# A change to a kernel

A Trainium2 kernel in raw Bass. Each change is traced through the code before it is run; then its result is given, and at the end why.

## The inputs

From the reference program:

~~~python
D_MODEL = 1024
BATCH = 1
SEQ = 256
DEPTH = 1
LRU_WIDTH = 1024
LRU_BLOCKS = 16
LRU_BLOCK_W = LRU_WIDTH // LRU_BLOCKS
CONV_WIDTH = 4
LRU_C = 8.0
HEAD_DIM = 64
N_Q_HEADS = 16
N_KV_HEADS = 4
Q_PER_KV = N_Q_HEADS // N_KV_HEADS
ATTN_WIDTH = N_Q_HEADS * HEAD_DIM
KV_WIDTH = N_KV_HEADS * HEAD_DIM
WINDOW = 128
BLOCK = 128
ROPE_THETA = 10000.0
D_FF = 2816
MACARON_SCALE = 0.5
NORM_EPS = 1e-6
MASK_VALUE = -1e30
IN_WIDTH = 2 * LRU_WIDTH + ATTN_WIDTH + 2 * KV_WIDTH + 2 * D_MODEL
IN_SPLITS = (
    LRU_WIDTH,
    2 * LRU_WIDTH,
    2 * LRU_WIDTH + ATTN_WIDTH,
    2 * LRU_WIDTH + ATTN_WIDTH + KV_WIDTH,
    2 * LRU_WIDTH + ATTN_WIDTH + 2 * KV_WIDTH,
    2 * LRU_WIDTH + ATTN_WIDTH + 2 * KV_WIDTH + D_MODEL,
)
DEPTH_2 = 2
CONV_WIDTH_2 = 512
CONV_GROUPS = 8
CONV_K = 3
MLA_HEADS = 8
MLA_Q_LORA = 256
MLA_KV_LORA = 128
MLA_NOPE = 64
MLA_ROPE = 32
MLA_V = 64
MLA_QK = MLA_NOPE + MLA_ROPE
DIL_PATTERNS = ((128, 1), (512, 4), (2048, 16))
DIL_HEADS = 8
def setup_inputs(seed=0):
    out = dict(first_inputs(seed))
    for name, value in second_inputs(seed + 1).items():
        if name != "x":
            out[name + "_2"] = value
    return out
def setup_inputs(seed=0):
    import zlib
    import numpy as np
    out = dict(_drawn_inputs(seed))
    spreads = {}
    factors = {'lru_b_a': 8.0,
     'lru_b_x': 8.0,
     'attn_sinks': 2.697,
     'ffn2_post_g': 3.133,
     'norm_g_2': 4.304,
     'b_gate_2': 4.319,
     'conv_b_2': 25.754,
     'q_a_norm_g_2': 8.0,
     'kv_a_norm_g_2': 8.0,
     'mla_q_norm_g_2': 8.0,
     'mla_k_norm_g_2': 8.0,
     'dil_q_norm_g_2': 30.447,
     'dil_k_norm_g_2': 30.14}
    for name, (base, spread) in spreads.items():
        noise = np.random.default_rng([zlib.crc32(name.encode()), seed]).standard_normal(out[name].shape)
        drawn = base * np.exp(spread * noise) if base else spread * noise
        out[name] = jnp.asarray(drawn.astype(out[name].dtype))
    for name, factor in factors.items():
        out[name] = (out[name] * factor).astype(out[name].dtype)
    return out
~~~

## The kernel

This version passes the check below. Parts that the changes do not touch are left out, as marked.

~~~python
import math
from contextlib import ExitStack
import concourse.bass as bass
import numpy as np
from concourse import mybir
F32 = mybir.dt.float32
F32R = mybir.dt.float32r
ALU = mybir.AluOpType
ACT = mybir.ActivationFunctionType
AX = mybir.AxisListType
P = 128
SEQ = 256
TOK = SEQ // P
D = 1024
KD = D // P
# ... lines 16 to 27 left out
HEAD = 64
HALF = HEAD // 2
# ... lines 30 to 33 left out
MLA_HEADS = 8
NOPE = 64
ROPE2 = 32
QK = NOPE + ROPE2
# ... lines 38 to 54 left out
LAYER_CHUNKS = 22
# ... lines 56 to 68 left out
        at, after = layer_at(layer), layer_at(layer + 1)
# ... lines 70 to 87 left out
C_MASK1 = C_GAIN + KD
# ... lines 89 to 94 left out
B_CONVB, B_BA, B_BX, B_LAM, B_SINK = 56, 64, 72, 80, 88
# ... lines 96 to 98 left out
L_GCOL = L_GK + ROPE2
# ... lines 100 to 132 left out
def block_program(nc, x, weights, consts, params1, gains, lru_w, layer_params, gate_bias, out):
    ctx = ExitStack()
    with ctx:
# ... lines 136 to 142 left out
        x_hi = sb("x_hi", [P, KD, SEQ], F32R, ROW)
        x_lo = sb("x_lo", [P, KD, SEQ], F32R, ROW)
        y1_hi = sb("y1_hi", [P, KD, SEQ], F32R, ROW)
        y1_lo = sb("y1_lo", [P, KD, SEQ], F32R, ROW)
        y2_hi = sb("y2_hi", [P, KD, SEQ], F32R, ROW)
        y2_lo = sb("y2_lo", [P, KD, SEQ], F32R, ROW)
        res = sb("res", [P, TOK, D])
        norm = sb("norm", [P, TOK, D])
# ... lines 151 to 163 left out
        first_gain = cst[:, C_GAIN:C_GAIN + KD]
# ... lines 165 to 171 left out
        arena = sb("arena", [P, ARENA])
        tail_at = -(-(arena_at + 4 * FFN_TAIL) // ROW) * ROW
        tail_hi = nc.alloc_sbuf_tensor_at("tail_hi", [P, TAIL_SLOTS, TILE], F32R, offset=tail_at)
        tail_lo = nc.alloc_sbuf_tensor_at("tail_lo", [P, TAIL_SLOTS, TILE], F32R, offset=tail_at + 4 * TAIL_SLOTS * TILE)
        def view(at, *shape):
            n = int(np.prod(shape))
            assert at + n <= ARENA, (at, shape)
            flat = arena[:, at:at + n]
            if len(shape) == 1:
                return flat
            names = "abcd"[:len(shape)]
            return flat.rearrange(f"p ({' '.join(names)}) -> p {' '.join(names)}",
# ... lines 184 to 190 stand in the diff
        soft = view(2176, 6, KD)
        sink_exp = view(2224, TOK * Q_HEADS)
        kv_tok = view(2304, TOK, 512)
        q_t = view(3328, KD, SEQ)
        k_t = view(5376, KV_HEADS // 2, SEQ)
        gate_t = view(5888, 2, TOK, D)
        xb = view(9984, KD, XB_W)
        xc = view(12064, KD, SEQ)
        lru_a = view(14112, KD, SEQ)
        lru_i = view(16160, KD, SEQ)
        lru_e = view(18208, KD, SEQ)
        q_tok = view(14112, TOK, D)
        lru_tl = view(9984, KD, SEQ)
        gelu = norm[:, :, :].rearrange("p t (f s) -> p (t f) s", s=SEQ)
        merged1 = view(18208, TOK, D)
# ... lines 206 to 214 left out
        ga_t = view(11520, 3, TOK, D)
# ... lines 216 to 222 left out
        merged2 = view(17664, TOK, D)
        merge_tmp2 = view(17664 + 2048, TOK, 512)
        ff_b = view(11008, TOK, FF_STEP)
        pre_rows = [None, view(3328, D), view(2304, D), view(5888, D), view(9472, D)]
# ... lines 227 to 250 left out
        def pair(fill):
            return psum[:, 2 * (fill % 2):2 * (fill % 2) + 2, :]
# ... lines 253 to 256 left out
        def second_half(fill):
            return pair(fill).rearrange("p b n -> p (b n)")
# ... lines 259 to 261 left out
        def head_bank(e):
            bank, f0, tok = HEAD_BANKS[e]
            return (psum[:, bank, :].rearrange("p (f q) -> p f q", q=P),
                    (slice(None), slice(f0, f0 + 4), slice(tok * P, (tok + 1) * P)))
# ... lines 266 to 322 left out
        lru_loaded = sem("lru_loaded")
# ... lines 324 to 327 left out
        ri_ready = sem("ri_ready")
# ... lines 329 to 368 left out
        (F_KV, F_Q0, F_Q1, F_XB0, F_XB1, F_GATE0, F_GATE1, F_R0, F_I0, F_GL0, F_R1, F_I1, F_GL1, F_GA0,
# ... lines 370 to 372 left out
        def freed(fill, layer=None):
            fills = FILLS1 if layer is None else FILLS2
            who = fills[fill]
            n = fills[:fill + 1].count(who)
            if layer is None:
                return FREED[who], n
            return FREED[who], At(FILLS1.count(who) + n, layer, FILLS2.count(who))
# ... lines 380 to 385 left out
        def _(sp):
# ... lines 387 to 396 left out
            for h in range(2):
                part = slice(512 * h, 512 * (h + 1))
                sp.wait_ge(x_ready, done + 2 + h)
                sp.dma_start(out[P:2 * P, part], res[:, 1, part]).then_inc(x_stored, 16)
            sp.wait_ge(x_stored, 16 * 3)
        @block.gpsimd
        def _(pool):
# ... lines 404 to 426 left out
            def pre_root(n, tok):
                pool.wait_ge(squares_ready, TOK * n + tok + 1)
                inverse_root(tok, 1, D, rstd_ready)
                pool.wait_ge(rstd_ready, TOK * n + tok + 1)
            def post_root(n, tok):
                pool.wait_ge(post_squares, TOK * n + tok + 1)
                inverse_root(2 + tok, 1, D, post_rstd, (0.5, 1.0, 0.5)[n])
# ... lines 434 to 443 left out
            for l in range(LAYERS):
# ... lines 445 to 447 left out
                def dil(j):
                    pool.wait_ge(dil_sums, At(j + 1, l, 6))
                    inverse_root(8 + 16 * (j % 2), 16, HEAD, dil_rstd)
# ... lines 451 to 463 left out
        def _(act):
# ... lines 465 to 485 left out
            def post_square(n, tok, last):
# ... lines 487 to 490 left out
                act.activation(norm[:, tok, :], wide(4 + 2 * tok, D), ACT.Square,
# ... lines 492 to 498 left out
            def first_copy(tok, ks):
                for k in ks:
                    if k % 4 == 0:
                        act.wait_ge(norm_turned, 2 * tok + k // 4 + 1)
                    ins = act.activation(x_hi[:, k, tok * P:(tok + 1) * P],
                                         first_turned(tok, k), ACT.Copy,
                                         scale=first_gain[:, k:k + 1])
# ... lines 506 to 509 left out
            def bank_copies(dst, f0, src, scale, done):
                for b in range(2):
                    act.activation(dst[:, f0 + 2 * b:f0 + 2 * b + 2, :].rearrange("p f s -> p (f s)"),
                                   src[:, 512 * b:512 * (b + 1)], ACT.Copy, scale=scale).then_inc(done, 1)
# ... lines 514 to 517 left out
            def swish(f, i, tok, base):
# ... lines 519 to 527 left out
                act.activation(ff_t[:, tok, :], psum[:, gate_bank(i, tok), 0:FF_STEP], ACT.Tanh,
                               scale=ff_scale[:, tok:tok + 1]).then_inc(swish_tanh, 1)
            def hidden_copy(f, i, toks):
                act.wait_ge(hidden_turned, hidden_count(f, i, toks))
                cols = slice(toks[0] * P, (toks[-1] + 1) * P)
# ... lines 533 to 535 left out
            def block1_scales():
                act.wait_ge(params_loaded, 16)
                act.wait_ge(small_loaded, 16)
                step.link(act.activation(soft[:, 0, :], par[:, B_LAM:B_LAM + KD], ACT.Abs))
                act.activation(soft[:, 1, :], soft[:, 0, :], ACT.Exp, scale=-1.0).then_inc(abs_exp, 1)
# ... lines 541 to 612 left out
            def exps(u, rows):
                act.wait_ge(max_ready, u)
                for n, (lo, hi, col) in enumerate(rows):
                    ins = act.activation(probs[:, lo:hi], probs[:, lo:hi], ACT.Exp,
                                         bias=scores_max[:, n:n + 1], accum_out=scores_sum[:, col:col + 1])
# ... lines 618 to 623 left out
            act.dma_start(cst[:, 0:C_MASK1], consts[:, 0:C_MASK1]).then_inc(ident_loaded, 16)
            act.wait_ge(power_set, 1)
            act.activation(scores_max[:, 0:1], power[:, 0:1], ACT.Tanh)
            act.wait_ge(ident_loaded, 16)
            first_copy(0, range(0, 4))
            refill(0, 1)
            refill(0, 1)
            first_copy(0, range(4, 8))
            refill(0, 1)
            refill(0, 1)
            pre_square(0, 0)
            first_copy(1, range(8))
# ... lines 636 to 642 stand in the diff
            act.activation(kv_tok, pair(F_KV), ACT.Copy).then_inc(act_freed, 1)
            for q in range(4, 8):
                refill(MIX_AT + q)
            rows1 = [[(j * P * (qt + 1), (j + 1) * P * (qt + 1), qt * Q_HEADS + min(heads) + j)
                      for j in range(len(heads))] for qt, heads in UNITS1]
            def scale_probs(u):
                act.wait_ge(sums_inverted, u - UNITS1_BY_DVE + 1)
                for lo, hi, col in rows1[u]:
                    ins = act.activation(probs[:, lo:hi], probs[:, lo:hi], ACT.Copy, scale=sum_recip[:, col:col + 1])
                ins.then_inc(probs_scaled, 1)
            def heads_copy(e):
                v, part = head_bank(e)
                act.wait_ge(values_ready, (1, 2, 4, 6)[e])
                act.activation(y2_hi[part], v, ACT.Copy).then_inc(heads_hi, 1)
            def sink_part(u):
                qt, heads = UNITS1[u]
# ... lines 659 to 674 stand in the diff
                ins.then_inc(tl_ready, 1)
            def decay(half):
                act.wait_ge(tl_ready, half + 1)
                for f in range(4 * half, 4 * half + 4):
                    ins = act.activation(lru_a[:, f, :], lru_a[:, f, :], ACT.Exp, scale=c4[:, f:f + 1],
                                         bias=c4[:, f:f + 1])
                ins.then_inc(decay_ready, 1)
            for c in range(2, MIX_CHUNKS - 2):
                t = At(MIX_AT + 4 * c)
                u = c - 6
                if c == 5:
                    act.wait_ge(qk_turned, 1)
                    act.activation(q_t[:, 0:4, :].rearrange("p a s -> p (a s)"), wide(4, 1024), ACT.Copy,
                                   scale=HEAD ** -0.5).then_inc(q_copied, 1)
                if 0 <= u - 1 < len(UNITS1):
                    probs_copy(At(u))
                if c == 7:
                    chunk_done(t)
                    act.activation(gelu[:, 4:8, :], pair(F_GATE1).rearrange("p b (f s) -> p (b f) s", s=SEQ), ACT.Copy
                                   ).then_inc(act_freed, 1)
                    tanh_part(0, 0)
# ... lines 696 to 698 left out
                if c in (2, 3):
                    h = c - 2
                    act.activation(q_tok[:, :, h * 512:(h + 1) * 512], pair(F_Q0 + h), ACT.Copy).then_inc(act_freed, 1)
                if c in (4, 5):
                    h = c - 4
                    act.activation(xb[:, 4 * h:4 * h + 4, CONV1 - 1:XB_W],
                                   pair(F_XB0 + h).rearrange("p b (f s) -> p (b f) s", s=SEQ), ACT.Copy
                                   ).then_inc(act_freed, 1)
                    act.wait_ge(edge_cleared, 1)
                    act.wait_ge(*freed(F_XB0 + h))
                    for f in range(4 * h, 4 * h + 4):
                        ins = act.activation(xc[:, f, :], xb[:, f, 0:SEQ], ACT.Identity,
                                             scale=par[:, B_CONVW + f:B_CONVW + f + 1],
                                             bias=par[:, B_CONVB + f:B_CONVB + f + 1])
                    ins.then_inc(conv_begun, 1)
                if c == 6:
                    act.activation(gelu[:, 0:4, :], pair(F_GATE0).rearrange("p b (f s) -> p (b f) s", s=SEQ), ACT.Copy
                                   ).then_inc(act_freed, 1)
                if c == 7:
                    tanh_part(0, 1)
                    act.wait_ge(*freed(F_GATE1))
                    act.activation(lru_e.rearrange("p f s -> p (f s)"), gelu.rearrange("p f s -> p (f s)"), ACT.Square
                                   ).then_inc(gelu_squared, 1)
                if 8 <= c <= 11:
                    j = c - 8
                    act.activation(gate_t[:, j // 2, :, (j % 2) * 512:(j % 2 + 1) * 512],
                                   pair((F_GL0, F_GL1, F_GA0, F_GA1)[j]), ACT.Tanh, scale=0.5).then_inc(act_freed, 1)
# ... lines 726 to 728 left out
                if c == 8:
                    tanh_part(1, 0)
                    tanh_part(1, 1)
                    heads_copy(0)
                    act.wait_ge(gelu_arg, 2)
                    act.activation(lru_e.rearrange("p f s -> p (f s)"), lru_e.rearrange("p f s -> p (f s)"),
                                   ACT.Tanh, scale=GELU_C * GELU_A).then_inc(gelu_tanh, 1)
                if c == 9:
                    act.wait_ge(decay_ready, 2)
                    act.wait_ge(gelu_ready, 2)
                    act.activation(lru_e.rearrange("p f s -> p (f s)"), lru_a.rearrange("p f s -> p (f s)"),
# ... lines 740 to 759 left out
                if c == 9:
                    act.wait_ge(sqrt_arg, 1)
                    flat = lru_e.rearrange("p f s -> p (f s)")
                    act.activation(flat, flat, ACT.Sqrt, scale=0.25).then_inc(sqrt_done, 1)
# ... lines 764 to 788 left out
            for l in range(LAYERS):
# ... lines 790 to 796 left out
                rows_mla = [[(j * P * (qt + 1), (j + 1) * P * (qt + 1), qt * MLA_HEADS + h)
                             for j, h in enumerate(heads)] for qt, heads in UNITS_MLA]
                rows_dil = [[(j * 512, (j + 1) * 512, qt * DIL_HEADS + h) for j, h in enumerate(heads)]
# ... lines 800 to 802 left out
                def dil_evict(j):
# ... lines 804 to 808 left out
                    act.activation(z, pair(fill_of(1 + j)), ACT.Copy).then_inc(act_freed, 1)
                def dil_square(j):
# ... lines 811 to 813 left out
                    act.wait_ge(*freed(fill_of(1 + j), l))
                    act.activation(probs[:, :].rearrange("p (t n) -> p t n", t=TOK), z, ACT.Square
                                   ).then_inc(dil_squares, 1)
                def dil_copy(j):
                    act.wait_ge(dil_turned, At(j + 1, l, 6))
                    dst, g = (dil_q, j) if j < 3 else (dil_k, j - 3)
                    gain = lp[:, (L_DQ, L_DK)[j // 3] + g:(L_DQ, L_DK)[j // 3] + g + 1]
                    turned = wide(4, 1024)
                    for f in range(4):
                        ins = act.activation(grouped(dst[:, 4 * g + f, :]), strided(turned[:, f * SEQ:(f + 1) * SEQ]),
                                             ACT.Copy, scale=gain)
                    ins.then_inc(dil_copied, 1)
                for c in range(1, LAYER_CHUNKS + 2):
# ... lines 827 to 834 left out
                    if c == 3:
# ... lines 836 to 840 left out
                        act.activation(mla_v.rearrange("p t (h n) -> p (t h) n", n=HEAD), up[:, :, NOPE:P],
# ... lines 842 to 844 left out
                    if c == 1:
                        z = norm[:, 0, :].rearrange("p (t n) -> p t n", t=TOK)
                        for n, (lo, hi) in enumerate(((0, 256), (256, 384))):
                            for tok in range(TOK):
                                ins = act.activation(z[:, tok, lo:hi], pair(0)[:, tok, lo:hi], ACT.Square,
# ... lines 850 to 852 left out
                        act.activation(z[:, :, 0:416], pair(0)[:, :, 0:416], ACT.Copy).then_inc(act_freed, 1)
# ... lines 854 to 861 left out
                    if 8 <= c <= 10:
                        act.activation(dil_v[:, c - 8, :, :], pair(fill_of(c - 1)), ACT.Copy).then_inc(act_freed, 1)
                    if c in (11, 12):
                        z = norm[:, c - 11, :].rearrange("p (t n) -> p t n", t=TOK)
                        act.activation(z, pair(fill_of(c - 1)), ACT.Tanh, scale=0.5).then_inc(silu_tanh, 1)
                    if c == 13:
                        act.wait_ge(values_ready, At(UB + 3, l, UNITS_LAYER))
                        act.activation(a_c, pair(fill_of(c - 1)).rearrange("p b (f s) -> p (b f) s", s=SEQ), ACT.Copy
                                       ).then_inc(act_freed, 1)
                    if c == 16:
                        act.activation(a_z, pair(fill_of(c - 1)).rearrange("p b (f s) -> p (b f) s", s=SEQ), ACT.Tanh,
                                       scale=0.5).then_inc(silu_tanh, 1)
                    if c == 9:
                        act.dma_start(ga_t[:, :, 0, :], gate_bias[l, :, :].rearrange("p (m n) -> p m n", n=D)
                                      ).then_inc(bias_loaded, 16)
                    if 17 <= c <= 22:
                        i = c - 17
                        pre = ga_t[:, i // 2, :, (i % 2) * 512:(i % 2 + 1) * 512]
                        act.wait_ge(*freed(fill_of(c - 1), l))
                        act.activation(pre, pre, ACT.Tanh, scale=0.5).then_inc(gate_squashed, 1)
# ... lines 882 to 884 left out
                    if c == 2:
                        act.wait_ge(lora_turned, At(1, l, 1))
                        for k in range(3):
                            gain = lp[:, L_QA + k:L_QA + k + 1]
                            act.activation(y2_hi[:, 4 + k, :], wide(4, 1024)[:, k * SEQ:(k + 1) * SEQ], ACT.Copy,
                                           scale=gain).then_inc(lora_hi, 1)
# ... lines 891 to 895 left out
                    if c == 8:
                        for r in range(2):
                            act.wait_ge(mla_turned, At(r + 1, l, 4))
                            act.activation(mla_t[0:QK, 4 * r:4 * r + 4, :].rearrange("p h s -> p (h s)"),
                                           wide((6, 4)[r % 2], 1024)[0:QK, :], ACT.Copy,
                                           scale=lp[0:QK, L_GCOL + r // 2:L_GCOL + r // 2 + 1]
# ... lines 902 to 906 left out
                    if c == 8:
                        for r in range(2, 4):
                            act.wait_ge(mla_turned, At(r + 1, l, 4))
                            act.activation(mla_t[0:QK, 4 * r:4 * r + 4, :].rearrange("p h s -> p (h s)"),
                                           wide((6, 4)[r % 2], 1024)[0:QK, :], ACT.Copy,
                                           scale=lp[0:QK, L_GCOL + r // 2:L_GCOL + r // 2 + 1]
# ... lines 913 to 928 left out
                    if c == 17:
                        act.wait_ge(ya_ready, At(1, l, 1))
                        act.activation(y1_hi[:, 0:4, :], a_z, ACT.Copy, scale=0.5).then_inc(ya_hi, 1)
# ... lines 932 to 957 left out
        def _(dve):
# ... lines 959 to 970 left out
            def rest(out_, in_, scale, hi):
                return dve.scalar_tensor_tensor(out_, in_, scale, hi.bitcast(F32), ALU.mult, ALU.subtract)
            def bank_rests(lo, hi, f0, src, scale, copied, n, done):
                for b in range(2):
                    fs = slice(f0 + 2 * b, f0 + 2 * b + 2)
                    dve.wait_ge(copied, (n + (b + 1)))
                    rest(lo[:, fs, :].rearrange("p f s -> p (f s)"), src[:, 512 * b:512 * (b + 1)], scale,
                         hi[:, fs, :].rearrange("p f s -> p (f s)")).then_inc(done, 1)
            def post_scale(n, tok):
                dve.wait_ge(gain_loaded, 16 * (n + 1))
                dve.wait_ge(post_squares, TOK * n + tok + 1)
                step.link(dve.tensor_tensor(norm[:, tok, :], wide(4 + 2 * tok, D), gain_row, ALU.mult))
# ... lines 983 to 995 left out
            def x_rest(n, tok):
                for b in range(2):
                    part = (slice(None), slice(4 * b, 4 * b + 4), slice(tok * P, (tok + 1) * P))
                    dve.wait_ge(norm_hi, norm_count(n, tok, b))
                    dve.tensor_tensor(x_lo[part], psum[:, 4 + 2 * tok + b, :].rearrange("p (k s) -> p k s", s=P),
                                      x_hi[part].bitcast(F32), ALU.subtract).then_inc(norm_lo, 1)
            def first_rest(tok, ks):
                for k in ks:
                    if k % 2 == 0:
                        dve.wait_ge(norm_hi, norm_count(0, tok, k // 2))
                    part = (slice(None), k, slice(tok * P, (tok + 1) * P))
                    ins = rest(x_lo[part], first_turned(tok, k),
                               first_gain[:, k:k + 1], x_hi[part])
# ... lines 1009 to 1030 left out
            def hidden_rest(f, i, toks):
                dve.wait_ge(hidden_hi, hidden_count(f, i, toks))
                cols = slice(toks[0] * P, (toks[-1] + 1) * P)
# ... lines 1034 to 1100 left out
            def rows(n, width):
# ... lines 1102 to 1182 left out
            def add_sinks(u):
                part = slice(*sums_of(u))
# ... lines 1185 to 1194 left out
            def heads_rest(e):
                v, part = head_bank(e)
# ... lines 1197 to 1228 left out
            def gate_input(half):
                fs = slice(4 * half, 4 * half + 4)
                dve.wait_ge(*freed((F_I0, F_I1)[half]))
# ... lines 1232 to 1236 left out
            dve.wait_ge(*freed(F_KV))
# ... lines 1238 to 1246 left out
            def add_product1(h):
                part = slice(h * 512, (h + 1) * 512)
                dve.wait_ge(weights_used, MIX_AT + 4 * (14 + h))
                gated(merge_tmp1, gate_t[:, 1, :, part], F_PA0 + h).then_inc(dve_freed, 1)
                dve.wait_ge(*freed(F_PA0 + h))
                dve.tensor_tensor(merged1[:, :, part], merged1[:, :, part], merge_tmp1, ALU.add
                                  ).then_inc(merged_ready, 1)
            for c in range(2, MIX_CHUNKS - 2):
# ... lines 1255 to 1287 left out
                if c == 3:
                    dve.wait_ge(*freed(F_Q1))
# ... lines 1290 to 1348 left out
            for l in range(LAYERS):
# ... lines 1350 to 1365 left out
                def dil_norm(j):
                    at = 8 + 16 * (j % 2)
                    dve.wait_ge(dil_rstd, At(j + 1, l, 6))
                    dve.wait_ge(*freed(fill_of(1 + j), l))
# ... lines 1370 to 1386 left out
                def gate_heads(u, places, gate):
                    dve.wait_ge(values_ready, At(UB + u, l, UNITS_LAYER))
                    qt = places[0]
                    part = gate[:, :, places[1]:places[2]:places[3]]
# ... lines 1391 to 1404 left out
                def add_product(m, h):
                    part = slice(h * 512, (h + 1) * 512)
                    dve.wait_ge(gate_squashed, At(2 * m + h + 1, l, GATE_CHUNKS))
                    fill = fill_of(LAYER_CHUNKS) + 2 * m + h
                    if m == 0:
                        gated(merged2[:, :, part], ga_t[:, 0, :, part], fill).then_inc(dve_freed, 1)
                        return
                    gated(merge_tmp2, ga_t[:, m, :, part], fill).then_inc(dve_freed, 1)
                    dve.wait_ge(*freed(fill, l))
# ... lines 1414 to 1420 left out
                for c in range(1, LAYER_CHUNKS + 2):
# ... lines 1422 to 1430 left out
                    if c == 14:
                        dve.wait_ge(weights_used, t)
                        dve.wait_ge(*freed(fill_of(12), l))
# ... lines 1434 to 1485 left out
                    if c == 1:
                        dve.wait_ge(lora_rstd, At(2, l, 2))
                        dve.wait_ge(*freed(0, l))
# ... lines 1489 to 1536 left out
                    if c == 6:
                        for n, at in enumerate((L_GQ, L_GK)):
                            part = qk[:, :, n * MLA_HEADS:(n + 1) * MLA_HEADS, NOPE:]
                            gain = lp[:, at:at + ROPE2].unsqueeze(1).unsqueeze(1)
                            step.mark(dve.tensor_tensor(part, part, gain.broadcast_to([P, TOK, MLA_HEADS, ROPE2]),
# ... lines 1542 to 1578 left out
                dve.tensor_tensor(res[:, 0, :], res[:, 0, :], wide(4, D), ALU.add).then_inc(x_ready, 1)
                if l + 1 < LAYERS:
# ... lines 1581 to 1586 left out
                    dve.tensor_tensor(res[:, 1, :], res[:, 1, :], wide(6, D), ALU.add).then_inc(x_ready, 1)
# ... lines 1588 to 1591 left out
                else:
                    for h in range(2):
                        part = slice(512 * h, 512 * (h + 1))
                        dve.wait_ge(weights_used, t + (10, 12)[h])
                        dve.tensor_tensor(res[:, 1, part], res[:, 1, part], psum[:, 6 + h, :], ALU.add
# ... lines 1597 to 1599 left out
        def _(pe):
# ... lines 1601 to 1608 left out
            def rows_product(t, tok, xs, ks, width, out_of, first, last, rows=None):
                stride = max(width, 512)
                rows = rows or (lambda v, k: v[:, k, tok * P:(tok + 1) * P])
                parts = [(n0, min(n0 + 512, width), j, k) for n0 in range(0, width, 512) for j, k in enumerate(ks)]
                for n0, n1, j, k in parts:
                    lh = [rows(v, k) for v in xs]
# ... lines 1615 to 1618 left out
                for n0, n1, j, k in parts:
                    ins = pe.matmul(out_of(tok, n0, n1), rows(xs[0], k),
# ... lines 1621 to 1635 left out
            def dense_features(t, q, out_):
# ... lines 1637 to 1644 left out
                for f, j in parts:
                    ins = pe.matmul(out_[:, f // 2, (f % 2) * SEQ:(f % 2 + 1) * SEQ],
                                    slot(t)[1][:, j * 512 + f * P:j * 512 + (f + 1) * P], x_hi[:, 2 * q + j, :],
                                    start=False, stop=2 * q + j == KD - 1, skip_group_check=True)
# ... lines 1649 to 1658 left out
            def turn_norm(n, tok):
                pe.wait_ge(pre_scaled, TOK * (n - 1) + tok + 1)
                for k in range(KD):
# ... lines 1662 to 1665 left out
            def turn_first(tok, b):
                pe.wait_ge(x_loaded[tok], 16)
                if tok:
                    pe.wait_ge(norm_lo, norm_count(0, 0, KD // 2 - 1))
# ... lines 1670 to 1681 left out
            def down(f, i, tok, j):
# ... lines 1683 to 1687 left out
                ins = one_half(t, tok, (y1_hi[:, h:, :], y1_lo[:, h:, :]), (j,), D,
                               lambda tok_, n0, n1: wide(4 + 2 * tok_, D)[:, n0:n1], i == 0 and j == 0, last and j == 1)
# ... lines 1690 to 1773 left out
            def first_chunks(n, base, widths, begun=0):
                for tok in range(TOK):
                    for c in range(2):
                        for q in range(4):
                            if tok == 0 and c == 1 and q == 3:
                                turn_norm(n, 1)
                            if tok or 4 * c + q >= begun:
                                norm_product(n, base + 4 * c + q, tok, q, pair(c)[:, tok, :], widths[c])
            def fill_ready(fill, l=None):
                if fill >= 2:
                    pe.wait_ge(*freed(fill - 2, l))
# ... lines 1785 to 1791 left out
            def turn_probs(ready, u, places):
                pe.wait_ge(ready, u)
                for b, at in enumerate(places):
# ... lines 1795 to 1802 left out
            ffn(0, lambda: norm_product(1, MIX_AT, 0, 0, pair(0)[:, 0, :], 512))
            def q_rows(h, qt):
                return q_t[HEAD * (h % 2):HEAD * (h % 2 + 1), h // 2, qt * P:(qt + 1) * P]
            def k_rows(h, width):
                return k_t[HEAD * (h % 2):HEAD * (h % 2 + 1), h // 8, 0:width]
            def v_cols(h, s):
                kv = 2 * (h // 8) + h % 2
                return kv_tok[:, s, (KV_HEADS + kv) * HEAD:(KV_HEADS + kv + 1) * HEAD]
# ... lines 1811 to 1814 left out
            def values1(u):
# ... lines 1816 to 1821 left out
                for s in range(qt + 1):
                    for i in range(2):
                        first = (i * (qt + 1) + s) * n
                        ins = pe.matmul(psum[i * HEAD:(i + 1) * HEAD, bank, at:at + n], v_cols(min(heads) + i, s),
# ... lines 1826 to 1844 left out
                    piece(j, 1)
                if following is not None:
                    turn_norm(following, 0)
                piece(7, 1)
            def turn_merged1(half):
                pe.wait_ge(merged_ready, half + 1)
                out_ = second_half(F_PA0) if half else wide(4, 1024)
                for f in range(4):
                    for tok in range(TOK):
                        ins = turn(out_[:, f * SEQ + tok * P:f * SEQ + (tok + 1) * P],
                                   merged1[:, tok, (4 * half + f) * P:(4 * half + f + 1) * P])
                ins.then_inc(merged_turned, 1)
# ... lines 1857 to 1869 stand in the diff
            first_chunks(1, MIX_AT, (512, 512), 1)
            for c in range(2, MIX_CHUNKS - 1):
                t = At(MIX_AT + 4 * c)
                u = c - 6
                if c < len(chunk_fill) and c != 12:
                    fill_ready(chunk_fill[c])
                def unit_scores():
                    qt, heads = UNITS1[u]
                    width = P * (qt + 1)
                    if u:
                        probs_read(At(u))
                    else:
# ... lines 1882 to 1888 left out
                for q in range(4):
# ... lines 1890 to 1893 left out
                    if c in (11, 12):
                        h, k = PAIRED[4 * (c - 11) + q]
                        pe.wait_ge(lru_lo, k // 2 + 1)
                        dense(t + q, (y1_hi, y1_lo), (2 * k, 2 * k + 1), 512,
                              lambda tok, n0, n1: pair(F_PL0 + h)[:, tok, :], k == 0, k == 3)
                    elif 3 <= c <= 6:
                        dense_features(t + q, q, pair(chunk_fill[c]))
                    elif c < 15:
                        xs = (x_hi, x_lo) if c < 11 else (y2_hi, y2_lo)
                        dense(t + q, xs, (2 * q, 2 * q + 1), 512,
                              lambda tok, n0, n1: pair(chunk_fill[c])[:, tok, :], q == 0, q == 3)
# ... lines 1905 to 1908 left out
                    if c == 4 and q == 3:
                        pe.wait_ge(rope_ready, 1)
                        for pr in range(KD):
# ... lines 1912 to 1934 left out
            ffn(1, lambda: norm_product(3, LAYER_AT, 0, 0, pair(0)[:, 0, :], 416))
            for l in range(LAYERS):
                base = At(LAYER_AT, l, LAYER_TILES)
                UB = len(UNITS1)
                def unit_items(u):
                    if u < len(UNITS_MLA):
                        qt, heads = UNITS_MLA[u]
                        width = P * (qt + 1)
                        return [(wide(4, 1024)[:, n * width:(n + 1) * width], mla_t[0:QK, h, qt * P:(qt + 1) * P],
                                 mla_t[0:QK, MLA_HEADS + h, 0:width]) for n, h in enumerate(heads)]
                    qt, heads = DIL_UNITS[u - len(UNITS_MLA)]
                    own = slice(qt * P, (qt + 1) * P)
                    items = []
                    for g, lo, hi, keys in ((0, 0, 256, slice(0, SEQ)), (1, 256, 384, own), (2, 384, 512, own)):
                        for n, h in enumerate(heads):
                            r = slice(HEAD * n, HEAD * (n + 1))
# ... lines 1951 to 1953 left out
                def unit_values(u):
# ... lines 1955 to 1964 left out
                    else:
                        qt, heads = DIL_UNITS[u - len(UNITS_MLA)]
                        ins = head_pair(heads[0], qt, [(b, dil_v[:, g, qt if s_ is None else s_, :])
                                                       for b, (g, s_) in enumerate(DIL_BLOCKS)], (0, 4))
                    ins.then_inc(values_ready, 1)
                def head_pair(h, qt, blocks, first):
                    out_ = psum[:, 6 + qt, (h // 2) * P:(h // 2 + 1) * P]
                    for n, (b, v) in enumerate(blocks):
                        for i in range(2):
                            cols = slice((h + i) * HEAD, (h + i + 1) * HEAD)
                            at = (first[i] + b) * P
                            ins = pe.matmul(out_[i * HEAD:(i + 1) * HEAD, :], v[:, cols], probs_t[:, at:at + P],
# ... lines 1977 to 2002 left out
                for c in range(2, LAYER_CHUNKS):
                    t = chunk_at(base, c)
                    u = c - 9
                    fill = fill_of(c)
                    fill_ready(fill, l)
                    for q in range(4):
                        if 10 <= c <= 15:
                            dense_features(t + q, q, pair(fill))
                        elif 7 <= c <= 9:
                            dense_strided(t + q, q, pair(fill))
                        else:
                            dense(t + q, (x_hi, x_lo), (2 * q, 2 * q + 1), 512,
                                  lambda tok, n0, n1: pair(fill)[:, tok, :], q == 0, q == 3)
# ... lines 2016 to 2045 left out
                    if c == 2:
                        pe.wait_ge(*freed(1, l))
                        for tok in range(TOK):
                            if tok:
                                pe.wait_ge(*freed(2, l))
# ... lines 2051 to 2071 left out
                for m in range(3):
# ... lines 2073 to 2078 left out
                    for h in range(2):
                        fill = fill_of(LAYER_CHUNKS) + 2 * m + h
                        fill_ready(fill, l)
                        for q in range(2):
                            if m == 2 and h == 0:
                                pe.wait_ge(heads_lo, At(7 + q, l, 4))
                            dense(t + (2 * h + q), xs, (2 * q, 2 * q + 1), 512,
                                  lambda tok, n0, n1: pair(fill)[:, tok, :], q == 0, q == 1)
# ... lines 2087 to 2090 left out
def weight_tiles(named):
    tiles = []
    def chunk(w, c0, width=512, ks=2):
        part = w[:, c0:c0 + width]
        if part.shape[1] < width:
            part = np.concatenate([part, np.zeros((part.shape[0], width - part.shape[1]), np.float32)], 1)
        for k in range(0, w.shape[0], ks * P):
            tile = part[k:k + ks * P].reshape(ks, P, width).transpose(1, 0, 2).reshape(P, ks * width)
            if ks * width < TILE:
                tile = np.concatenate([tile, np.zeros((P, TILE - ks * width), np.float32)], 1)
# ... lines 2101 to 2104 left out
    def ffn(w_gu, w_down):
        def gate_up(i):
            a = i * FF_STEP
            chunk(np.concatenate([w_gu[:, a:a + FF_STEP], w_gu[:, D_FF + a:D_FF + a + FF_STEP]], 1), 0)
        def down(i):
            chunk(w_down[i * FF_STEP:(i + 1) * FF_STEP], 0, D, 1)
# ... lines 2111 to 2118 left out
    w_q = w[:, q:q + 1024].reshape(D, Q_HEADS, HEAD)[:, head_order()].reshape(D, 1024)
# ... lines 2120 to 2125 left out
    w_attn = named["w_proj_attn"][0].reshape(Q_HEADS, HEAD, D)[head_order()].reshape(1024, D)
# ... lines 2127 to 2149 left out
    return np.stack(tiles)
def head_order():
    return np.array([(2 * j + i) * (Q_HEADS // KV_HEADS) + g for j in range(2) for g in range(4) for i in range(2)])
def constants(first_gain):
    c = np.zeros((P, N_CONST), np.float32)
    c[:, C_GAIN:C_GAIN + KD] = columns(first_gain)
    c[:, C_IDENT:C_IDENT + P] = np.eye(P)
    q, s = np.arange(P)[:, None], np.arange(SEQ)[None, :]
    back = P + q - s
    c[:, C_MASK1:C_MASK1 + SEQ] = np.where((back >= 0) & (back < P), 0.0, NEG)
    c[:, C_MASK2:C_MASK2 + SEQ] = np.where(back >= 0, 0.0, NEG)
    place = np.arange(SEQ)
# ... lines 2162 to 2164 left out
    for g, qt, keys in tiles:
        dist = token[qt * P:(qt + 1) * P, None] - token[keys][None, :]
        ok = (dist >= 0) & (dist % DILATIONS[g] == 0) & (dist <= DILATIONS[g] * DIL_BACK)
        c[:, at:at + len(keys)] = np.where(ok, dist, BIG)
        at += len(keys)
    for at, half in ((C_ROPE1, HALF), (C_ROPE2, ROPE2 // 2)):
        inv = np.float32(10000.0) ** (-np.arange(half, dtype=np.float32) / np.float32(half))
        ang = np.arange(SEQ, dtype=np.float32)[:, None] * inv[None, :]
        table = np.stack([np.cos(ang), np.sin(ang)]).astype(np.float32).reshape(2, TOK, P, half)
        c[:, at:at + 2 * TOK * half] = table.transpose(2, 0, 1, 3).reshape(P, -1)
    return c
def columns(v):
    return v.reshape(-1, P).T
def kernel(**inputs):
    import concourse.bacc as bacc
    from concourse.bass_utils import run_bass_kernel_spmd
    named = {k: np.asarray(v) for k, v in inputs.items()}
# ... lines 2182 to 2199 stand in the diff
        + [columns(named["conv_b_2"][l]), columns(named["q_a_norm_g_2"][l]), columns(named["kv_a_norm_g_2"][l])]
        + [columns(np.concatenate([named[n][l, g]] * 2)) for n in ("dil_q_norm_g_2", "dil_k_norm_g_2")
           for g in range(DIL_GROUPS)]
        + [np.broadcast_to(named[n][l, NOPE:], (P, ROPE2)) for n in ("mla_q_norm_g_2", "mla_k_norm_g_2")]
        + [np.concatenate([named[n][l, :NOPE], np.ones(P - NOPE, np.float32)])[:, None]
           for n in ("mla_q_norm_g_2", "mla_k_norm_g_2")], 1)
        for l in range(LAYERS)])
    gate_bias = np.broadcast_to(named["b_gate_2"][:, None, :], (LAYERS, P, 3 * D))
    arrays = {
        "x": named["x"].reshape(SEQ, D), "weights": weight_tiles(named), "consts": constants(named["ffn1_pre_g"][0]),
        "params1": params1, "gains": gains, "lru_w": lru_w, "layer_params": layer_params,
        "gate_bias": gate_bias,
    }
    arrays = {k: np.ascontiguousarray(v) for k, v in arrays.items()}
    nc = bacc.Bacc("TRN2", target_bir_lowering=False, num_devices=1, dynamic_dma_scratch_size=1024)
    args = [nc.dram_tensor(k, v.shape, F32, kind="ExternalInput").ap() for k, v in arrays.items()]
    out = nc.dram_tensor("out", (SEQ, D), F32, kind="ExternalOutput").ap()
    block_program(nc, *args, out)
    result = run_bass_kernel_spmd(nc, [arrays], core_ids=[0])
    return result.results[0]["out"].reshape(1, SEQ, D)
~~~

## The check

Each version is built for the chip and then run in the instruction-level simulator with its race detector on. The run must end, and the outputs must be finite and agree with the reference within bounds. A version can fail by a data race, a semaphore race, a deadlock, NaN or inf, wrong values, a read of memory that it has not written, or a refusal by the build. The simulator fills memory that was never written with NaN and refuses most reads of bytes that still belong to an earlier tile.

## Change 1, to the kernel above

~~~diff
--- before.py
+++ after.py
@@ -184,7 +184,7 @@
                                   **{n_: s for n_, s in zip(names[:-1], shape[:-1])})
         XB_W = SEQ + CONV1 - 1
         gain_row = view(1024, D)
-        lru_blocks = view(0, 2, KD, P)
+        lru_blocks = view(0, KD, P)
         par = view(2048, N_B1)
         half_bias = view(2152, 2 * KD)
         c4 = view(2168, KD)
@@ -636,7 +636,7 @@
             pre_square(0, 1)
             ffn(0, FFN1_AT)
             x_copy(1, 1)
-            act.dma_start(lru_blocks.rearrange("p a f d -> p (a f d)"), lru_w).then_inc(lru_loaded, 16)
+            act.dma_start(lru_blocks.rearrange("p f d -> p (f d)"), lru_w).then_inc(lru_loaded, 16)
             for q in range(1, 4):
                 refill(MIX_AT + q)
             chunk_done(MIX_AT + 4)
@@ -659,16 +659,18 @@
                 cols = slice(qt * Q_HEADS + min(heads), qt * Q_HEADS + min(heads) + len(heads))
                 act.activation(sink_exp[:, cols], sum_recip[:, cols], ACT.Exp).then_inc(sink_done, 1)
             act.wait_ge(fold_ready, 2)
-            def tanh_part(half, which):
-                act.wait_ge(ri_ready, 2 * half + which + 1)
-                fill = (F_R0, F_I0, F_R1, F_I1)[2 * half + which]
-                dst = lru_i if which else lru_a
-                for j in range(4):
-                    f = 4 * half + j
-                    ins = act.activation(dst[:, f, :], pair(fill)[:, j // 2, (j % 2) * SEQ:(j % 2 + 1) * SEQ],
-                                         ACT.Tanh, scale=0.5, bias=half_bias[:, which * KD + f:which * KD + f + 1])
+            def tanh_part(half, part):
+                act.wait_ge(ri_ready, 2 * half + part + 1)
+                fill = (F_R0, F_I0, F_R1, F_I1)[2 * half + part]
+                for f in range(4 * half + 2 * part, 4 * half + 2 * part + 2):
+                    for dst, rows in ((lru_a, slice(0, HEAD)), (lru_i, slice(HEAD, P))):
+                        for i in range(2):
+                            ins = act.activation(dst[HEAD * i:HEAD * (i + 1), f, :],
+                                                 pair(fill)[rows, i, (f % 2) * SEQ:(f % 2 + 1) * SEQ], ACT.Tanh,
+                                                 scale=0.5, bias=half_bias[rows, i * KD + f:i * KD + f + 1])
                 ins.then_inc(act_freed, 1)
             def decay_tanh(half):
+                act.wait_ge(*freed((F_I0, F_I1)[half]))
                 for f in range(4 * half, 4 * half + 4):
                     ins = act.activation(lru_tl[:, f, :], lru_a[:, f, :], ACT.Tanh, scale=c4[:, f:f + 1],
                                          bias=c4[:, f:f + 1])
@@ -1857,13 +1859,14 @@
             def gates_ri(half):
                 pe.wait_ge(conv_done, half + 1)
                 pe.wait_ge(lru_loaded, 16)
-                for which in range(2):
-                    fill = (F_R0, F_I0, F_R1, F_I1)[2 * half + which]
+                for part in range(2):
+                    fill = (F_R0, F_I0, F_R1, F_I1)[2 * half + part]
                     fill_ready(fill)
-                    for j in range(4):
-                        f = 4 * half + j
-                        ins = pe.matmul(pair(fill)[:, j // 2, (j % 2) * SEQ:(j % 2 + 1) * SEQ],
-                                        lru_blocks[:, which, f, :], xc[:, f, :], start=True, stop=True)
+                    for f in range(4 * half + 2 * part, 4 * half + 2 * part + 2):
+                        for i in range(2):
+                            head = slice(HEAD * i, HEAD * (i + 1))
+                            ins = pe.matmul(pair(fill)[:, i, (f % 2) * SEQ:(f % 2 + 1) * SEQ], lru_blocks[head, f, :],
+                                            xc[head, f, :], start=True, stop=True)
                     ins.then_inc(ri_ready, 1)
             chunk_fill = [F_KV, F_Q0, F_Q1, F_XB0, F_XB1, F_GATE0, F_GATE1, F_GL0, F_GL1, F_GA0, F_GA1,
                           F_PL0, F_PL1, F_PA0, F_PA1]
@@ -2182,18 +2185,14 @@
     params1 = np.concatenate(
         [columns(named[n][0]) for n in ("ffn1_pre_g", "mix_pre_g", "ffn2_pre_g")]
         + [columns(named["conv_w"][0, k]) for k in range(CONV1)]
-        + [columns(named[n][0]) for n in ("conv_b", "lru_b_a", "lru_b_x", "lru_lambda")]
+        + [columns(named["conv_b"][0])]
+        + [np.concatenate([named[n][0].reshape(KD, 2, HEAD)[:, i].T for n in ("lru_b_a", "lru_b_x")]) for i in range(2)]
+        + [columns(named["lru_lambda"][0])]
         + [np.broadcast_to(named["attn_sinks"][0][head_order()], (P, Q_HEADS))], 1)
     gains = np.stack([np.broadcast_to(g, (P, D)) for g in [named[n][0] for n in (
         "ffn1_post_g", "mix_post_g", "ffn2_post_g", "mix_pre_g", "ffn2_pre_g")] + list(named["norm_g_2"])])
-    lru_w = np.zeros((P, 2, KD, P), np.float32)
-    for a, name in enumerate(("lru_w_a", "lru_w_x")):
-        w = named[name][0]
-        for f in range(KD):
-            for i in range(2):
-                part = slice(HEAD * i, HEAD * (i + 1))
-                lru_w[part, a, f, part] = w[2 * f + i]
-    lru_w = lru_w.reshape(P, -1)
+    lru_w = np.stack([named[n][0] for n in ("lru_w_a", "lru_w_x")], 2)
+    lru_w = lru_w.reshape(KD, 2, HEAD, 2 * HEAD).transpose(1, 2, 0, 3).reshape(P, D)
     layer_params = np.stack([np.concatenate(
         [columns(named["norm_g_2"][l])]
         + [columns(named["conv_w_2"][l, k]) for k in range(CONV2)]
~~~

### Trace

1. The diff, in order.
 - `lru_blocks`: `view(0, 2, KD, P)` becomes `view(0, KD, P)`. Arena floats 0..2047 shrink to 0..1023.
 - The ACT DMA of `lru_w`: the rearrange loses the gate axis. Semaphore `lru_loaded` is unchanged.
 - `tanh_part`: `which` becomes `part`. Four activations on 128 partitions become eight on 64, into `lru_a` and `lru_i`. It touches `half_bias`, `ri_ready` and `act_freed`.
 - `decay_tanh`: a wait on `freed((F_I0, F_I1)[half])` is added.
 - `gates_ri`: K=64 matmuls, with bank index `i` within `pair(fill)`.
 - Host: bias columns of `params1`, and the packing of `lru_w`.

2. Shapes of the packed weights. The old code indexes `w[2 * f + i]` as a 64x64 block (rows in, columns out), so each array is (16, 64, 64). `np.stack(..., 2)` gives (16, 64, 2, 64). The reshape gives (f=8, i=2, in=64, 128) with column = gate*64 + out. `transpose(1, 2, 0, 3)` gives (i, in, f, column), and the reshape gives (128, 1024), since D = 1024 = KD*P. Row 64*i + in at columns f*128.. is head 2f+i. The two-dimensional view yields p, 8, 128, and the DMA sides are both [128, 1024]. This agrees with `lru_blocks[head, f, :]`.

3. Does the smaller view disturb a neighbour? `gain_row = view(1024, D)` occupied floats 1024..2047, which the old second half of the blocks also covered. The new view ends at 1023, so it touches strictly fewer bytes. `par` at 2048 is untouched. The waits that kept gain loads apart from the old block reads are not removed. No new overlap arises.

4. Bias columns. For i=0, `reshape(KD, 2, HEAD)[:, 0].T` is [64, 8]; joining a and x gives [128, 8]. Two such groups are 16 columns, as many as the two former ones. `conv_b` fills 56..63, the groups 64..79, lambda 80..87 = `B_LAM`, and sinks start at 88 = `B_SINK`. Thus column i*KD+f of the pair, row 0..63, is `lru_b_a` of head 2f+i, and rows 64..127 are `lru_b_x`. The line that makes `half_bias` is left out; its view is still 2*KD wide and the tanh lines use it as the biases in one run, with the same column count.

5. `gates_ri`, half 0, part 0: fill `F_R0`, f = 0, 1. Matmuls in order: (f0,i0) partitions 0..63 to bank 0 of the pair, columns 0..255; (f0,i1) partitions 64..127 to bank 1, columns 0..255; (f1,i0) bank 0, columns 256..511; (f1,i1) bank 1, columns 256..511. Part 1 does f = 2, 3 on `F_I0`, the other pair. Half 1, part 1 does f = 6, 7. Each output is [128, 256] from lhsT [64, 128] and rhs [64, 256], both operands starting on the same partition (0 or 64). That is the row-tile form the Trainium skill's TensorE page gives for K<128.

6. Can two row tiles collide in PSUM? The PSUM page of the Trainium skill warns that different row tiles may not write one bank at the same time. The bank index here is `i`, which is also the row tile, so row tile 0 only writes bank 0 of the pair and row tile 1 only bank 1. That closes it. Does the second `start=True` in a bank lose the first result? Per the same page only the bits are cleared, data stay, and no output accumulates across matmuls. All 512 columns of both banks are written before the part's `ri_ready` increment.

7. Is the last matmul's increment a completion of all four? The TensorE page states that matmuls complete in program order, and the increment is attached to (f, i=1), the last. `ri_ready` reaches 1, 2, 3, 4 as before. `fill_ready(fill)` and `conv_done` waits are kept, and half h needs only f in 4h..4h+3 of `xc`.

8. `tanh_part(0, 0)`: waits `ri_ready` >= 1, reads `F_R0`, f = 0, 1. For `lru_a`, rows 0..63: i=0 writes partitions 0..63, i=1 writes 64..127, from PSUM rows 0..63 of bank i. For `lru_i`, rows 64..127 go to partitions 0..63 and 64..127. Four outputs per f cover both buffers fully. The bias slice uses `rows`, the partitions of the input, and column i*KD+f: the value found in step 4. The f%2 column offset matches step 5.

9. Are the shifted operands legal for ScalarE? Input [64:128] with output [0:64] and the reverse occur. Each operand has 64 partitions starting at 0 or 64. The SBUF page says each operand is its own start address with one channel count, and ScalarE may read PSUM and write SBUF. Output is fp32. No printed rule demands equal start partitions; the Trainium skill does not say it for ScalarE outright.

10. Freeing. One `act_freed` increment per part, on the last activation. ACT is strict FIFO, so the last completing means all eight reads are done. The increments per fill match the old count, so `freed(...)` numbers hold for `F_R0`, `F_I0`, `F_R1` and `F_I1`.

11. Readers of `lru_i`: `gate_input(half)` waits `freed((F_I0, F_I1)[half])`. Half 0's f = 0..1 come from part 0 and 2..3 from part 1, both finished at that count. `xc` is also finished with by PE then, since that count follows `ri_ready` 2 or 4.

12. Readers of `lru_a`: formerly complete after part 0, now only after part 1. `decay_tanh` reads f = 4*half..4*half+3, hence its new wait on the second fill; this orders part 0 too. `decay` waits `tl_ready` and follows. The question is whether ACT can hang on its own increment: a call of `decay_tanh(0)` standing between `tanh_part(0, 0)` and `tanh_part(0, 1)` would wait for an increment behind it. The calls are in left-out lines. For half 1 the printed lines run `tanh_part(1, 0)` then `tanh_part(1, 1)` with nothing between. For half 0 only three left-out lines separate the two calls at c == 7, and nothing printed puts a decay call there. The printed code shows no cycle.

13. Early overwrite: `tanh_part(0, 0)` now writes `lru_i` (16160..18207) f = 0, 1 slightly earlier, and `lru_a` (14112..16159) f = 2, 3 later. `lru_a` overlays `q_tok`; its transposition was awaited at c == 5 by `qk_turned`. `q_tok` ends at 16160, so `lru_i` does not overlay it. `lru_tl` overlays `xb` and is written no earlier than before. No unordered pair appears.

14. Weighing. Layout, biases, banks and counts all agree. The riskiest new access is the `decay_tanh` read of `lru_a` rows now written by part 1, closed by `act.wait_ge(*freed((F_I0, F_I1)[half]))`; the remaining doubt is where half 0's unseen call stands, which would be a hang. The forecast is that the version passes.

Verdict before the run: it passes the check (chance of passing: 80 in 100).

### Result

The version passed the check. It also gave the right result on a Trainium2 chip.

## Why change 1 passed

A near version failed with a data race:

~~~text
RaceCondition: Single-core race (core 0)
READ(arena) without proper synchronization with prior op WRITE(arena) which is Activation instruction #206, but this READ is only synchronized with Activation instructions through #205.
Prior Instruction I-1593 : ACT Activation wait:S[ri_ready]>=2 out=[dt.float32@arena_set+14624:[[21760, 64], [1, 256]]] in=[dt.float32@psum_set:[[4096, 64], [1, 256]], dt.float32@arena_set+2154:[[21760, 64], [1, 1]], 0.5, 0] func=ActivationFunctionType.Tanh 
[cut]
~~~

From that version to this one:

~~~diff
--- before.py
+++ after.py
@@ -671,4 +671,5 @@
                 ins.then_inc(act_freed, 1)
             def decay_tanh(half):
+                act.wait_ge(*freed((F_I0, F_I1)[half]))
                 for f in range(4 * half, 4 * half + 4):
                     ins = act.activation(lru_tl[:, f, :], lru_a[:, f, :], ACT.Tanh, scale=c4[:, f:f + 1],
~~~

The change most easily breaks at `lru_a`. Under the old `tanh_part(half, 0)`, all four columns of a half of `lru_a` were written by the first call. Now the second call writes two of them, f = 2 and 3 for half 0, into the buffer `decay_tanh` reads. The line that keeps this right is `act.wait_ge(*freed((F_I0, F_I1)[half]))`, which waits for the `act_freed` increment on that second call's last activation.

The near version differs only by lacking this line. Its message names I-1593, waiting `ri_ready` >= 2 and writing arena float 14624 = 14112 + 2*256, so `lru_a` at f = 2; bias float 2154 = 2152 + 2 agrees with i = 0, f = 2. This is the first activation of `tanh_part(0, 1)`. The reader is cut off, but the only differing line is the wait at the head of `decay_tanh`, which reads `lru_a` at f = 2 when `half` is 0; that fits a read synchronised only through #205, one instruction short of #206.

The message asks that the read be synchronised with the earlier write of the same bytes. The repair is a semaphore wait on ACT, the engine that made the write, so issue order on one engine does not supply that. Which wait covered #205, and so protected the old code, is not printed.

The banks also hold: index `i` gives each row tile its own bank, so different row tiles do not write one bank at the same time, as the PSUM page warns.

The trace in hindsight. The forecast was right, and step 12 decided it: it saw `lru_a` complete "now only after part 1" and tied the added wait to that. The near version's run supports this. 

Step 12's placing of the half 0 `decay_tanh` call, and step 13's claim that `q_tok` was already transposed, rest partly on left-out lines; step 4 did not see the line that makes `half_bias`. The passing run settles the feared hang. The chip result, beyond the simulator, supports the shifted partitions that step 9 found unstated for ScalarE.

To carry over. When a change redistributes which of two calls writes a buffer, recheck every reader's wait against the last writer. A reader on the same ScalarE queue also needs a wait that covers that last write, or an explicit drain.
